# Intra-chunk score products of the gated linear recurrence: how the score bank is filled before the causal mask is applied

A Trainium2 kernel in Tile, reviewed for correctness before it was run.

## The reference

~~~python
import jax, jax.numpy as jnp
from jax import lax
import numpy as np
D_MODEL = 2048
BATCH = 1
SEQ = 128
DEPTH = 2
DEC_BATCH = 1
DEC_SEQ = 128
PAST_LEN = 128
GRID_W = 64
A_WIDTH = 1024
A_HEADS = 8
A_DK = A_WIDTH // A_HEADS
A_DV = A_WIDTH // A_HEADS
B_WIDTH = 1024
B_GROUPS = 4
B_CHUNK = 128
C_GROUPS = 4
SCAN_CHUNK = 64
D_FF = 5632
CONV_W = 3
N_HGRN_LAYERS = (DEPTH + 1) // 2
IN_WIDTH_0 = 5 * A_WIDTH + 2 * B_WIDTH
IN_SPLITS = (A_WIDTH, 2 * A_WIDTH, 3 * A_WIDTH, 4 * A_WIDTH, 5 * A_WIDTH, 5 * A_WIDTH + B_WIDTH)
EPS = 1e-6
kernel_name = 'hybrid_hgrn2_gmlp_fnet_convffn_diffusion_step'
def _rmsnorm(x, g):
    xf = x.astype(jnp.float32)
    y = xf * lax.rsqrt(jnp.mean(xf * xf, axis=-1, keepdims=True) + EPS)
    return (y * g.astype(jnp.float32)).astype(x.dtype)
def _gla_scan(q, k, v, logf, s0):
    bsz, n, h, _ = q.shape
    dv = v.shape[-1]
    nc = n // SCAN_CHUNK
    def blocks(t):
        return t.reshape(bsz, nc, SCAN_CHUNK, h, t.shape[-1]).transpose(1, 0, 3, 2, 4)
    q, k, v, logf = blocks(q), blocks(k), blocks(v), blocks(logf)
    b = jnp.cumsum(logf, axis=3)
    mid = SCAN_CHUNK // 2
    ref = b[:, :, :, mid - 1:mid, :]
    b_last = b[:, :, :, -1:, :]
    scores = jnp.einsum('nbhik,nbhjk->nbhij', q * jnp.exp(b - ref), k * jnp.exp(ref - b))
    lower = jnp.tril(jnp.ones((SCAN_CHUNK, SCAN_CHUNK), dtype=bool))
    scores = jnp.where(lower, scores, 0.0)
    o_intra = jnp.einsum('nbhij,nbhjv->nbhiv', scores, v)
    q_in = q * jnp.exp(b)
    k_out = k * jnp.exp(b_last - b)
    decay = jnp.exp(b_last[:, :, :, 0, :])
    def step(S, xs):
        qc, kc, vc, dc = xs
        o = jnp.einsum('bhik,bhkv->bhiv', qc, S)
        S = dc[..., None] * S + jnp.einsum('bhjk,bhjv->bhkv', kc, vc)
        return S, o
    s_final, o_inter = lax.scan(step, s0, (q_in, k_out, v, decay))
    o = (o_intra + o_inter).transpose(1, 0, 3, 2, 4).reshape(bsz, n, h, dv)
    return o, s_final
def _mixers_ab(h, w_in, lb_f, lb_b, gnorm, vnorm, ws, bs, w_out, s0):
    bsz, n, _ = h.shape
    f32 = jnp.float32
    proj = h @ w_in
    qa, fzf, fzb, ia, ga, ub, vb = jnp.split(proj, IN_SPLITS, axis=-1)
    def heads(t):
        return t.astype(f32).reshape(bsz, n, A_HEADS, -1)
    q = heads(jax.nn.silu(qa)) * (A_DK ** -0.5)
    v = heads(ia)
    def gates(fz, lb):
        lbh = lb.reshape(A_HEADS, A_DK)
        f = lbh + (1.0 - lbh) * jax.nn.sigmoid(heads(fz))
        return 1.0 - f, jnp.log(f)
    k_f, lf_f = gates(fzf, lb_f)
    k_b, lf_b = gates(fzb, lb_b)
    s0 = s0.astype(f32)
    o_fwd, s_fwd = _gla_scan(q, k_f, v, lf_f, s0[:, 0])
    o_rev, s_bwd = _gla_scan(jnp.flip(q, 1), jnp.flip(k_b, 1), jnp.flip(v, 1), jnp.flip(lf_b, 1), s0[:, 1])
    o_rec = _rmsnorm(o_fwd + jnp.flip(o_rev, 1), gnorm)
    out_a = (o_rec.reshape(bsz, n, A_WIDTH) * jax.nn.silu(ga.astype(f32))).astype(h.dtype)
    u = jax.nn.gelu(ub)
    vv = jax.nn.gelu(vb)
    nck = n // B_CHUNK
    cg = B_WIDTH // B_GROUPS
    vv = _rmsnorm(vv.reshape(bsz, nck, B_CHUNK, B_GROUPS, cg), vnorm.reshape(B_GROUPS, cg))
    mixed = jnp.einsum('gpq,bnqgc->bnpgc', ws, vv) + bs.T[:, :, None]
    out_b = u * mixed.reshape(bsz, n, B_WIDTH)
    out = jnp.concatenate([out_a, out_b], axis=-1) @ w_out
    return out, jnp.stack([s_fwd, s_bwd], axis=1)
def _fourier_mix(h):
    bsz, n, d = h.shape
    hf = h.astype(jnp.float32).reshape(bsz, n, C_GROUPS, d // C_GROUPS)
    return jnp.fft.fftn(hf, axes=(1, 3), norm='ortho').real.reshape(bsz, n, d).astype(h.dtype)
def _conv_ffn(h, w_up, cw, cb, w_down, n_rows):
    bsz, n, _ = h.shape
    up = (h @ w_up).reshape(bsz, n_rows, n // n_rows, 2 * D_FF)
    pad = jnp.pad(up, ((0, 0), (0, 0), (1, 1), (0, 0)))
    conv = pad[:, :, :-2] * cw[0] + pad[:, :, 1:-1] * cw[1] + pad[:, :, 2:] * cw[2] + cb
    gate, val = jnp.split(conv.reshape(bsz, n, 2 * D_FF), 2, axis=-1)
    return (jax.nn.silu(gate) * val) @ w_down
def setup_inputs(seed: int = 0) -> dict:
    key = jax.random.key(seed)
    ks = iter(jax.random.split(key, 48))
    def nrm(shape, scale):
        return scale * jax.random.normal(next(ks), shape, jnp.float32)
    def gain(shape):
        return 1.0 + 0.01 * jax.random.normal(next(ks), shape, jnp.float32)
    d = D_MODEL
    inp = {}
    inp['x_prompt'] = nrm((BATCH, SEQ, d), 1.0)
    inp['x_sample'] = nrm((DEC_BATCH, DEC_SEQ, d), 1.0)
    inp['state_l0_hgrn'] = nrm((DEC_BATCH, 2, A_HEADS, A_DK, A_DV), 0.5)
    inp['c'] = nrm((DEC_BATCH, d), 1.0)
    inp['c_ctx'] = nrm((d,), 1.0)
    inp['mod_w_0'] = nrm((d, 6 * d), 0.5 * d ** -0.5)
    inp['mod_b_0'] = nrm((6 * d,), 0.01)
    inp['norm1_0'] = gain((d,))
    inp['w_in_0'] = nrm((d, IN_WIDTH_0), d ** -0.5)
    inp['hgrn_lb'] = nrm((2, N_HGRN_LAYERS + 1, A_WIDTH), 1.0)
    inp['hgrn_gnorm_0'] = gain((A_DV,))
    inp['gmlp_vnorm_0'] = gain((B_WIDTH,))
    inp['gmlp_ws_0'] = nrm((B_GROUPS, B_CHUNK, B_CHUNK), B_CHUNK ** -0.5)
    inp['gmlp_bs_0'] = nrm((B_GROUPS, B_CHUNK), 0.1)
    inp['w_out_0'] = nrm((A_WIDTH + B_WIDTH, d), (A_WIDTH + B_WIDTH) ** -0.5)
    inp['norm2_0'] = gain((d,))
    inp['ffn_up_0'] = nrm((d, 2 * D_FF), d ** -0.5)
    inp['ffn_conv_w_0'] = nrm((CONV_W, 2 * D_FF), CONV_W ** -0.5)
    inp['ffn_conv_b_0'] = nrm((2 * D_FF,), 0.01)
    inp['ffn_down_0'] = nrm((D_FF, d), D_FF ** -0.5)
    inp['mod_w_1'] = nrm((d, 6 * d), 0.5 * d ** -0.5)
    inp['mod_b_1'] = nrm((6 * d,), 0.01)
    inp['norm1_1'] = gain((d,))
    inp['w_out_1'] = nrm((d, d), d ** -0.5)
    inp['norm2_1'] = gain((d,))
    inp['ffn_up_1'] = nrm((d, 2 * D_FF), d ** -0.5)
    inp['ffn_conv_w_1'] = nrm((CONV_W, 2 * D_FF), CONV_W ** -0.5)
    inp['ffn_conv_b_1'] = nrm((2 * D_FF,), 0.01)
    inp['ffn_down_1'] = nrm((D_FF, d), D_FF ** -0.5)
    inp['final_norm'] = gain((d,))
    return inp
def reference(x_prompt, x_sample, state_l0_hgrn, c, c_ctx,
              mod_w_0, mod_b_0, norm1_0, w_in_0, hgrn_lb, hgrn_gnorm_0, gmlp_vnorm_0, gmlp_ws_0, gmlp_bs_0,
              w_out_0, norm2_0, ffn_up_0, ffn_conv_w_0, ffn_conv_b_0, ffn_down_0,
              mod_w_1, mod_b_1, norm1_1, w_out_1, norm2_1, ffn_up_1, ffn_conv_w_1, ffn_conv_b_1, ffn_down_1,
              final_norm):
    layers = [
        {'mod_w': mod_w_0, 'mod_b': mod_b_0, 'norm1': norm1_0, 'norm2': norm2_0, 'up': ffn_up_0,
         'cw': ffn_conv_w_0, 'cb': ffn_conv_b_0, 'down': ffn_down_0, 'w_in': w_in_0, 'gnorm': hgrn_gnorm_0,
         'vnorm': gmlp_vnorm_0, 'ws': gmlp_ws_0, 'bs': gmlp_bs_0, 'w_out': w_out_0},
        {'mod_w': mod_w_1, 'mod_b': mod_b_1, 'norm1': norm1_1, 'norm2': norm2_1, 'up': ffn_up_1,
         'cw': ffn_conv_w_1, 'cb': ffn_conv_b_1, 'down': ffn_down_1, 'w_out': w_out_1},
    ]
    lb_all = jnp.cumsum(jax.nn.softmax(hgrn_lb.astype(jnp.float32), axis=1), axis=1)
    def run_trunk(x, cond, s0_list, n_rows):
        states = []
        for l in range(DEPTH):
            p = layers[l]
            mod = (jax.nn.silu(cond) @ p['mod_w'] + p['mod_b'])[:, None, :]
            sh1, sc1, g1, sh2, sc2, g2 = jnp.split(mod, 6, axis=-1)
            h = _rmsnorm(x, p['norm1']) * (1.0 + sc1) + sh1
            if l % 2 == 0:
                j = l // 2
                mix, s = _mixers_ab(h, p['w_in'], lb_all[0, j], lb_all[1, j], p['gnorm'], p['vnorm'],
                                    p['ws'], p['bs'], p['w_out'], s0_list[j])
                states.append(s)
            else:
                mix = _fourier_mix(h) @ p['w_out']
            x = x + g1 * mix
            h = _rmsnorm(x, p['norm2']) * (1.0 + sc2) + sh2
            x = x + g2 * _conv_ffn(h, p['up'], p['cw'], p['cb'], p['down'], n_rows)
        return _rmsnorm(x, final_norm), states
    zero_state = jnp.zeros((x_prompt.shape[0], 2, A_HEADS, A_DK, A_DV), jnp.float32)
    y_prompt, ctx_states = run_trunk(x_prompt, c_ctx[None, :], [zero_state] * N_HGRN_LAYERS, 1)
    state_l0_hgrn_new = ctx_states[0].astype(x_prompt.dtype)
    n_rows = x_sample.shape[1] // GRID_W
    y_sample, _ = run_trunk(x_sample, c, [state_l0_hgrn], n_rows)
    return (y_prompt, y_sample, state_l0_hgrn_new)
_first_inputs = setup_inputs
def setup_inputs(seed=0):
    import zlib
    import numpy as np
    out = dict(_first_inputs(seed))
    spreads = {}
    factors = {'state_l0_hgrn': 8.0,
     'mod_b_0': 2.721,
     'norm1_0': 6.189,
     'hgrn_gnorm_0': 8.0,
     'gmlp_vnorm_0': 8.0,
     'gmlp_bs_0': 3.723,
     'norm2_0': 8.0,
     'ffn_conv_b_0': 8.0,
     'mod_b_1': 5.163,
     'norm1_1': 8.0,
     'norm2_1': 8.0,
     'ffn_conv_b_1': 8.0,
     'final_norm': 5.667}
    for name, (base, spread) in spreads.items():
        noise = np.random.default_rng([zlib.crc32(name.encode()), seed]).standard_normal(out[name].shape)
        drawn = base * np.exp(spread * noise) if base else spread * noise
        out[name] = __import__('jax').numpy.asarray(drawn.astype(out[name].dtype))
    for name, factor in factors.items():
        out[name] = (out[name] * factor).astype(out[name].dtype)
    return out
_narrow_inputs = setup_inputs
def setup_inputs(seed=0):
    out = dict(_narrow_inputs(seed))
    wider = {'hgrn_gnorm_0': 5.19,
     'gmlp_vnorm_0': 5.93,
     'norm2_0': 4.48,
     'ffn_conv_b_0': 4.93,
     'norm1_1': 12.0,
     'norm2_1': 7.14,
     'ffn_conv_b_1': 7.34,
     'final_norm': 6.35}
    for name, times in wider.items():
        mean = out[name].mean()
        out[name] = (mean + times * (out[name] - mean)).astype(out[name].dtype)
    return out
_drawn_inputs = setup_inputs
def setup_inputs(seed=0):
    import zlib
    import numpy as np
    out = dict(_drawn_inputs(seed))
    spreads = {}
    factors = {'norm1_1': 4.024}
    for name, (base, spread) in spreads.items():
        noise = np.random.default_rng([zlib.crc32(name.encode()), seed]).standard_normal(out[name].shape)
        drawn = base * np.exp(spread * noise) if base else spread * noise
        out[name] = __import__('jax').numpy.asarray(drawn.astype(out[name].dtype))
    for name, factor in factors.items():
        out[name] = (out[name] * factor).astype(out[name].dtype)
    return out
~~~

## The kernel before

This version passed the check below.

Parts that the change does not touch are left out, as marked.

~~~python
from collections import deque
from contextlib import ExitStack
import numpy as np
import concourse.bass as bass
import concourse.tile as tile
from concourse import mybir
from concourse._compat import with_exitstack
F32 = mybir.dt.float32
F32R = mybir.dt.float32r
U8 = mybir.dt.uint8
BF16 = mybir.dt.bfloat16
AF = mybir.ActivationFunctionType
ALU = mybir.AluOpType
PSUM = bass.MemoryType.PSUM
P = 128
D = 2048
KD = D // P
T = 256
HEADS = 8
FF = 5632
NFT = FF // P
CUTS = (16, 16, 12)
EPS = 1e-6
N_SPILL = 7
C_BUFS = 4
ROWS_POOL = "rows"
SCALE_DVE = {0, 1, 2, 5, 12}
AFFINE_DVE = {3, 4, 7, 11, 15}
CHUNKS = (2, 2, 4, 4, 4)
RAW_BUFS = 4
EARLY_BUFS = 4
HL_BUFS = 3
ACC_BUFS = 4
FILL = (2, 2, 0)
JUMP = 0
U_STEP = 2
O_SCALE = lambda nc: nc.vector
BOTH = ("raw", "pieces")
SQ_DVE = 3
P_SUM = lambda nc: nc.gpsimd
SPARE = 2
THROUGH = 1
H_BUFS = 3
EARLY_DVE = (9, 11, 13)
EARLY_RATE = 0.8
SHARE_FROM = 2
EVAC_DVE = {0, 1}
FNET_MODS = (0, 1, 2, 2, 1, 2, 1, 2, 2)
U_STAT = 0
U_LAG = 6
RATES = ((0.78, 0.0), (0.88, 0.0), (0.4, 0.29), (0.65, 0.25), (0.13, 0.32))
DVE_MODS = {20, 24, 26, 28, 29, 32, 35, 36, 38, 44, 47}
MISC_BUFS = 3
C_N1, C_N2, C_FIN = (0, 32), (16, 48), 64
C_MODB = 80
C_LB = C_MODB + 2 * 96
C_GN = C_LB + 32
C_VN = C_GN + 1
N_CST = C_VN + 8
SLOT_B = (0, 1, 2, 3, 12, 13, 14, 15)
SLOT_A = (4, 5, 6, 7, 8, 9, 10, 11)
class Stream:
# ... lines 63 to 92 left out
    def run(self):
# ... lines 94 to 100 left out
        def loads():
            while state["dma"] < len(self.units):
# ... lines 103 to 110 left out
                u["tile"] = self.pools[pool].tile([P, width], F32, tag=pool, name=pool, bufs=self.bufs[pool])
# ... lines 112 to 116 left out
        def split_next():
# ... lines 118 to 121 left out
            wh = self.hl_pool.tile([P, 2, 512], F32R, tag="wh", name="wh")
            wl = self.hl_pool.tile([P, 2, 512], F32R, tag="wl", name="wl")
# ... lines 124 to 128 left out
            used(s)
            return True
        def loaded(s):
            loads()
# ... lines 133 to 199 left out
def backbone_kernel(ctx: ExitStack, tc: tile.TileContext, a: dict):
    nc = tc.nc
    const = ctx.enter_context(tc.tile_pool(name="const", bufs=1))
    raw_pool = ctx.enter_context(tc.tile_pool(name="raw", bufs=RAW_BUFS))
    hl_pool = ctx.enter_context(tc.tile_pool(name="hl", bufs=HL_BUFS))
    tmp = ctx.enter_context(tc.tile_pool(name="tmp", bufs=2))
    acc_pool = ctx.enter_context(tc.tile_pool(name="acc", bufs=ACC_BUFS, space=PSUM))
    misc_pool = ctx.enter_context(tc.tile_pool(name="misc", bufs=MISC_BUFS, space=PSUM))
    mod_pool = ctx.enter_context(tc.tile_pool(name="modacc", bufs=1, space=PSUM))
    phase = ExitStack()
    def mod_bank():
        return mod_pool.tile([P, 512], F32, tag="modacc", name="modacc")
    def misc():
        return misc_pool.tile([P, 512], F32, tag="misc", name="misc")
    def acc():
        return acc_pool.tile([P, 512], F32, tag="acc", name="acc")
    X = const.tile([P, KD, T], F32, name="X")
    HS = const.tile([P, KD, 516], F32R, name="HS")
    H = HS[:, :, 2:514]
    held = {}
    late = {}
    cst = const.tile([P, N_CST], F32, name="cst")
    mods = const.tile([P, 12, 2, KD], F32, name="mods")
    amul = const.tile([P, 2, KD], F32, name="amul")
    cs = const.tile([P, KD, 35], F32, name="cs")
    ident = const.tile([P, P], F32, name="ident")
    ones = const.tile([P, P], F32, name="ones")
    lb = const.tile([P, 2, 2, HEADS], F32, name="lb")
    ssum = const.tile([P, T], F32, name="ssum")
    rstd = const.tile([P, T], F32, name="rstd")
    st = Stream(tc, raw_pool, hl_pool)
    def open_g0():
        held["G0"] = const.tile([P, 16, 512], F32R, tag="g0", name="G0")
    def g0(i):
        return held["G0"][:, i]
    def vec(c, n=1):
        return cst[:, c : c + n]
    def setup():
        early = st.pools["early"]
        cond = early.tile([P, 2, KD], F32, tag="cond", name="cond", bufs=1)
        nc.sync.dma_start(out=cond, in_=a["cond"])
        nc.sync.dma_start(out=cst, in_=a["cst"])
        nc.sync.dma_start(out=ident, in_=a["ident"])
        for i in range(4):
            nc.sync.dma_start(out=X[:, 4 * i : 4 * i + 4], in_=a["x"][:, 4 * i : 4 * i + 4])
        nc.gpsimd.memset(cs, 0.0)
        nc.gpsimd.memset(ones, 1.0)
        raw_lb = vec(C_LB, 32).rearrange("p (d j h) -> p d j h", d=2, j=2)
        top = early.tile([P, 2, HEADS], F32, tag="lbtop", name="top", bufs=1)
        lbt = early.tile([P, 2, 2, HEADS], F32, tag="lbt", name="lbt", bufs=1)
        nc.vector.tensor_max(out=top, in0=raw_lb[:, :, 0], in1=raw_lb[:, :, 1])
        for j in range(2):
            nc.vector.tensor_sub(out=lbt[:, j], in0=raw_lb[:, :, j], in1=top)
        nc.scalar.activation(out=lbt, in_=lbt, func=AF.Exp)
        nc.vector.tensor_add(out=top, in0=lbt[:, 0], in1=lbt[:, 1])
        nc.vector.reciprocal(out=top, in_=top)
        nc.vector.tensor_mul(out=lb[:, 0], in0=lbt[:, 0], in1=top)
        nc.vector.tensor_scalar(
            out=lb[:, 1], in0=lb[:, 0], scalar1=-1.0, scalar2=1.0, op0=ALU.mult, op1=ALU.add
        )
        for g in range(2):
            nc.scalar.activation(out=cs[:, :, 3 + 4 * g], in_=cond[:, g], func=AF.Silu)
        for i in range(4):
            sq = early.tile([P, 4 * T], F32, tag="xsq", name="xsq", bufs=1)
            x4 = X[:, 4 * i : 4 * i + 4].rearrange("p k t -> p (k t)")
            nc.scalar.activation(out=sq, in_=x4, func=AF.Square)
            nc.vector.tensor_add(out=sq[:, 0:512], in0=sq[:, 0:512], in1=sq[:, 512:1024])
            if i == 0:
                nc.vector.tensor_add(out=ssum, in0=sq[:, 0:T], in1=sq[:, T:512])
            else:
                for k in range(2):
                    nc.vector.tensor_add(out=ssum, in0=ssum, in1=sq[:, k * T : (k + 1) * T])
        sum_tokens(ssum, True, True)
        norm_rows()()
    mx = {}
    def setup_mixers(pool):
        for name, shape, tag in (
            ("wsT", [P, 4, P], "wsT"),
            ("bs", [P, 4, P], "bs"),
            ("cmask", [P, 512], "E"),
        ):
            t = mx[name] = pool.tile(shape, F32, tag=tag, name=name)
            nc.sync.dma_start(out=t, in_=a[name])
        t = mx["mask"] = pool.tile([P, 512], U8, tag="mask", name="mask")
        nc.gpsimd.tensor_copy(out=t, in_=mx["cmask"])
        t = mx["zeros"] = pool.tile([P, P], F32R, tag="zeros", name="zeros")
        nc.gpsimd.tensor_scalar(out=t, in0=ident, scalar1=0.0, scalar2=None, op0=ALU.mult)
        t = mx["starts"] = pool.tile([P, T], F32, tag="starts", name="starts")
        nc.gpsimd.memset(t, 1.0)
        nc.gpsimd.memset(t.rearrange("p (c t) -> p c t", t=64)[:, :, 0:1], 0.0)
    def mod_close(ps, n, rows, store):
        ms = tmp.tile([P, 512], F32, tag="ms", name="ms", bufs=1)
        nc.scalar.copy(out=ms[:, : n * P], in_=ps[:, : n * P])
        def close():
            col = misc()
            for c in range(n):
                cc = slice(c * P, (c + 1) * P)
                nc.tensor.transpose(col[:, cc], ms[:, cc], ident)
            store(col[:, : n * P].rearrange("p (c j r) -> p r c j", j=4, r=32)[:, 0:rows])
        st.soon.append(close)
    def mod_first(kt0, n):
        ps = []
        width = n * P
        per = 2048 // width
        steps = KD // per
        def store(col):
            out = mods[:, 0:2, :, kt0 : kt0 + n]
            for g in range(2):
                nc.vector.tensor_reduce(
                    out=out[:, :, g], in_=col[:, 4 * g : 4 * g + 2], op=ALU.add, axis=mybir.AxisListType.X
                )
            bias = vec(C_MODB, 32).rearrange("p (s k) -> p s k", s=2)[:, :, kt0 : kt0 + n]
            for g in range(2):
                nc.vector.tensor_tensor(out=out[:, :, g], in0=out[:, :, g], in1=bias, op=ALU.add)
        def unit(s, u):
            def fn(raw):
                if s == 0 and u == 0:
                    ps.append(mod_bank())
                for k in range(per):
                    j = k % 4
                    nc.tensor.matmul(
                        ps[0][32 * j : 32 * j + 32, :width],
                        lhsT=cs[:, per * u + k, 3 - s : 35 - s],
                        rhs=raw[:, width * k : width * (k + 1)],
                        start=(s == 0 and u == 0 and k < 4),
                        stop=(s == 1 and u == steps - 1 and k >= per - 4),
                    )
                if s == 1 and u == steps - 1:
                    mod_close(ps[0], n, 8, store)
            return fn
        i0 = kt0 * 2
        for s in range(2):
            for u in range(steps):
                yield a["mod0"][i0 + s * steps + u], [dict(kind="raw", fn=unit(s, u))]
    def mod_section(s):
        ps = []
        begun = set()
        early_dve = [cg for cg in range(4) if 4 * s + cg in EARLY_DVE]
        on_pe = [cg for cg in range(4) if 4 * s + cg not in DVE_MODS and cg not in early_dve]
        left = [4]
        half = []
        def done(n=1):
# ... lines 342 to 361 left out
        def products(cg, u):
            def fn(raw):
# ... lines 364 to 366 left out
                for j in range(4):
                    nc.tensor.matmul(
                        ps[0][32 * j : 32 * j + 32, :],
                        lhsT=cs[:, 4 * u + j, 3 - cg : 35 - cg],
# ... lines 371 to 377 left out
        def sums(cg, u):
            def row(raw, g, h):
                if not half:
                    half.append(tmp.tile([P, 2, KD], F32, tag="half", name="half"))
                    nc.gpsimd.memset(half[0], 0.0)
                k = slice(1024 * h, 1024 * h + 1024)
                junk = late["pool"].tile([P, 1024], BF16, tag="junk", name="junk", bufs=1)
                nc.vector.scalar_tensor_tensor(
# ... lines 386 to 399 left out
        def quarters(cg, q, pair):
            def piece(raw, i):
                if "part" not in part:
                    part["part"] = held["mixers"].tile([P, 4, 2, KD], F32, tag=f"part{s}", name="part")
                t = 4 * cg + 2 * pair + i
                junk = held["mixers"].tile([P, 512], BF16, tag="junk", name="junk")
                for g in range(2):
                    nc.vector.scalar_tensor_tensor(
                        out=junk,
                        in0=raw[:, 512 * i : 512 * i + 512],
                        scalar=1.0,
                        in1=mx["rows"][:, g],
                        op0=ALU.mult,
                        op1=ALU.mult,
                        accum_out=part["part"][:, q, g, t : t + 1],
                    )
            def end():
                c = slice(4 * cg, 4 * cg + 4)
                nc.vector.tensor_reduce(
                    out=mods[:, s, :, c],
                    in_=part["part"][:, :, :, c].rearrange("p q g k -> p g k q"),
                    op=ALU.add,
                    axis=mybir.AxisListType.X,
# ... lines 423 to 426 left out
            return fn
        part = {}
        for cg in early_dve:
            for q in range(4):
# ... lines 431 to 439 left out
    def cond_rows():
        rows = late["rows"] = late["pool"].tile([P, 2, D], F32, tag="wide", name="rows", bufs=1)
# ... lines 442 to 446 left out
    def quarter_rows(q):
        st.finish_slow()
        rows = mx["rows"] = held["mixers"].tile([P, 2, 512], F32, tag="rows", name="rows")
# ... lines 450 to 488 left out
    def add_square(t):
        if t == 0:
            stat["late"] = []
        if t >= 12:
            sq = late["pool"].tile([P, T], F32, tag="sq4", name="sq4", bufs=4)
# ... lines 494 to 496 left out
        sq = tmp.tile([P, T], F32, tag="sq", name="sq")
        nc.gpsimd.tensor_tensor(out=sq, in0=X[:, t], in1=X[:, t], op=ALU.mult)
        if t == 0:
            nc.gpsimd.tensor_copy(out=ssum, in_=sq)
        else:
            nc.gpsimd.tensor_tensor(out=ssum, in0=ssum, in1=sq, op=ALU.add)
    def rsqrt_mean(sums, n, width):
        v = tmp.tile([P, width], F32, tag=f"rv{width}", name="rv")
        y = tmp.tile([P, width], F32, tag=f"ry{width}", name="ry")
        r = tmp.tile([P, width], F32, tag=f"rr{width}", name="rr")
# ... lines 507 to 517 left out
    def spread(r):
        out = []
        for g in range(r.shape[1]):
            d = tmp.tile([P, P], F32, tag="rd", name="rd", bufs=4)
# ... lines 522 to 524 left out
    def across(ps, spreads):
        for g, d in enumerate(spreads):
            nc.tensor.matmul(ps[:, g * P : (g + 1) * P], lhsT=d, rhs=ident, start=True, stop=True)
    def sum_tokens(x, first, last):
        if first:
            stat["ps"] = misc()
        for g in range(2):
            nc.tensor.matmul(
                stat["ps"][:, g : g + 1],
                lhsT=x[:, g * P : (g + 1) * P],
                rhs=ones[:, 0:1],
                start=(first and g == 0),
                stop=(last and g == 1),
                skip_group_check=True,
            )
    def statistics():
# ... lines 541 to 590 left out
    def plain_h(kt, shift):
        h = tmp.tile([P, T], F32, tag="h", name="h", bufs=H_BUFS)
        (nc.vector if kt in SCALE_DVE else nc.gpsimd).tensor_tensor(
            out=h, in0=X[:, kt], in1=rstd, op=ALU.mult
        )
        for g in range(2):
            s = slice(g * P, (g + 1) * P)
            by, on = amul[:, g, kt : kt + 1], mods[:, shift, g, kt : kt + 1]
            if kt in AFFINE_DVE:
# ... lines 600 to 607 left out
    def make_folded(kt, shift):
        h0, h1 = plain_h(kt, shift), plain_h(kt + 2, shift)
        e = tmp.tile([P, T], F32, tag="sq", name="fold")
# ... lines 611 to 614 left out
    def make_u(kt):
        u = tmp.tile([P, T], F32, tag="h", name="u", bufs=H_BUFS)
        for g in range(2):
            s = slice(g * P, (g + 1) * P)
            nc.vector.tensor_scalar(
                out=u[:, s], in0=X[:, kt, s], scalar1=amul[:, g, kt : kt + 1], scalar2=None, op0=ALU.mult
# ... lines 621 to 654 left out
    HI, LO = slice(0, T), slice(T, 512)
    def t_products(ps, wh, wl, rhs, kts, first, last):
        for j in range(4):
            b, jj = divmod(j, 2)
            c = slice(j * P, (j + 1) * P)
            for i, kt in enumerate(kts):
                for n, (w, xs) in enumerate(((wh, HI), (wh, LO), (wl, HI))):
                    nc.tensor.matmul(
                        ps[b][:, jj * T : (jj + 1) * T],
                        lhsT=w[:, i, c],
                        rhs=rhs(kt)[:, xs],
                        start=(kt == first and n == 0 and jj == 0),
                        stop=(kt == last and n == 2 and jj == 1),
                        skip_group_check=True,
                    )
    def u_products(ps, wh, wl, rhs, kts, first, last):
        for j in range(4):
            c = slice(j * P, (j + 1) * P)
            for kt in kts:
                w2 = wh[:, kt % 2, c], wl[:, kt % 2, c]
                for n, (w, x0, o0) in enumerate(((w2[0], 0, 0), (w2[0], 258, 2), (w2[1], 0, 0))):
                    nc.tensor.matmul(
                        ps[j][:, o0 : o0 + 258],
                        lhsT=w,
                        rhs=HS[:, kt, x0 : x0 + 258],
                        start=(kt == first and n == 0),
                        stop=(kt == last and n == 2),
                        skip_group_check=True,
                    )
    def n_products(ps, wh, wl, rhs, kts, first, last):
        for g in range(2):
            hi, lo = slice(g * P, (g + 1) * P), slice(T + g * P, T + (g + 1) * P)
            for i, kt in enumerate(kts):
                for n, (xs, w) in enumerate(((hi, wh), (hi, wl), (lo, wh))):
                    nc.tensor.matmul(
                        ps[g][:, :],
                        lhsT=rhs(kt)[:, xs],
# ... lines 692 to 721 left out
    def put_mixers():
        cur = {}
        class sp:
            @staticmethod
            def tile(*args, **kw):
                return held["mixers"].tile(*args, **{"bufs": 1, **kw})
        def begin():
            st.hurry()
            early.close()
            held["mixers"] = st.pools["quarter"] = phase.enter_context(tc.tile_pool(name="mixers", bufs=1))
            setup_mixers(held["mixers"])
            cur["p"] = sp.tile([P, 512], F32, tag="p", name="ptile")
            nc.gpsimd.memset(cur["p"], 0.0)
        zk = X.rearrange("p k t -> p (k t)").rearrange(
            "p (b w d h t) -> p b w d h t", b=2, w=2, d=2, h=2
# ... lines 737 to 750 left out
        def end_z(pair):
            def end(ps, spill=None):
                if pair >= 2:
                    st.until(("head", 2 * (pair - 2) + 1))
                Z, K = zk[:, pair % 2, 0], zk[:, pair % 2, 1]
# ... lines 756 to 768 left out
                def key():
                    nc.gpsimd.tensor_scalar(
                        out=K, in0=Z, scalar1=-1.0, scalar2=1.0, op0=ALU.mult, op1=ALU.add
                    )
# ... lines 773 to 777 left out
        def end_t(name, block, func):
            def end(ps, spill=None):
                if block:
                    st.until(("uses", name))
                t = cur[name] = sp.tile([P, 4, T], F32, tag=name, name=name)
# ... lines 783 to 785 left out
        def end_v(block):
            def end(ps, spill=None):
                if block:
                    st.until(("uses", "v"))
                v = cur["v"] = sp.tile([P, 2, 512], F32, tag="v", name="v")
# ... lines 791 to 800 left out
        def queue_head(pair, hh, pt):
            h = 2 * pair + hh
            c4 = h % 4
            vh = slice(c4 * P, (c4 + 1) * P)
            Z, K = zk[:, pair % 2, 0, :, hh], zk[:, pair % 2, 1, :, hh]
            q, v = cur["q"][:, c4], cur["v"]
            scale = float(P) ** -0.5
            t = {}
            def alloc(name, shape):
                t[name] = sp.tile(shape, F32, tag=name, name=name)
                return t[name]
            def chunks(x):
                return x.rearrange("p (c t) -> p c t", t=64)
            def part(g, d):
                return slice((2 * g + d) * P, (2 * g + d + 1) * P)
            def scan():
                s0 = alloc("s0", [P, 2, P])
                nc.scalar.dma_start(out=s0, in_=a["s0"][h])
                B = alloc("B", [P, 2, T])
                for d in range(2):
                    step = 1 if d == 0 else -1
                    nc.vector.tensor_tensor_scan(
                        out=B[:, d, ::step],
                        data0=mx["starts"],
                        data1=Z[:, d, ::step],
                        initial=0.0,
                        op0=ALU.mult,
                        op1=ALU.add,
                    )
            def diffs():
                Dt, E = alloc("D", [P, 2, T]), alloc("E", [P, 2, T])
                for d in range(2):
                    b = chunks(t["B"][:, d])
                    ref, end = (31, 32)[d], (63, 0)[d]
                    nc.gpsimd.tensor_tensor(
                        out=chunks(Dt[:, d]),
                        in0=b,
                        in1=b[:, :, ref : ref + 1].to_broadcast([P, 4, 64]),
                        op=ALU.subtract,
                    )
                    nc.gpsimd.tensor_tensor(
                        out=chunks(E[:, d]),
                        in0=b[:, :, end : end + 1].to_broadcast([P, 4, 64]),
                        in1=b,
                        op=ALU.subtract,
                    )
            def exps():
                nc.scalar.activation(out=Z, in_=t["D"], func=AF.Exp)
                nc.scalar.activation(out=t["D"], in_=t["D"], func=AF.Exp, scale=-1.0)
                nc.scalar.activation(out=t["E"], in_=t["E"], func=AF.Exp)
                nc.scalar.activation(out=t["B"], in_=t["B"], func=AF.Exp)
            def scaled():
                nc.gpsimd.tensor_tensor(out=t["D"], in0=K, in1=t["D"], op=ALU.mult)
                nc.gpsimd.tensor_tensor(out=t["E"], in0=K, in1=t["E"], op=ALU.mult)
                for d in range(2):
                    nc.vector.scalar_tensor_tensor(
                        out=Z[:, d], in0=q, scalar=scale, in1=Z[:, d], op0=ALU.mult, op1=ALU.mult
                    )
                for d in range(2):
                    nc.vector.scalar_tensor_tensor(
                        out=K[:, d], in0=q, scalar=scale, in1=t["B"][:, d], op0=ALU.mult, op1=ALU.mult
                    )
            def scores():
                ps, kt = misc(), misc()
                nc.tensor.matmul(ps[:, :], lhsT=mx["zeros"], rhs=H[:, 0], start=True, stop=True)
                for g in range(2):
                    for d in range(2):
                        s = slice(g * P, (g + 1) * P)
                        nc.tensor.transpose(kt[:, part(g, d)], t["E"][:, d, s], ident)
                        for ch in range(2):
                            o0 = 64 * ch
                            e, l = (0, 32) if d == 0 else (32, 0)
                            for j0, jn, i0 in ((0, 64, l), (e, 32, e)):
                                j0, i0 = o0 + j0, o0 + i0
                                nc.tensor.matmul(
                                    ps[j0 : j0 + jn, part(g, d).start + i0 : part(g, d).start + i0 + 32],
                                    lhsT=t["D"][:, d, g * P + j0 : g * P + j0 + jn],
                                    rhs=Z[:, d, g * P + i0 : g * P + i0 + 32],
                                    start=True,
                                    stop=True,
                                    skip_group_check=True,
                                )
                nc.vector.copy_predicated(out=cur["p"], mask=mx["mask"], data=ps)
                p2 = cur["p"].rearrange("p (g d t) -> p g d t", g=2, d=2)
                P_SUM(nc).tensor_tensor(
                    out=t["D"][:, 0].rearrange("p (g t) -> p g t", g=2), in0=p2[:, :, 0], in1=p2[:, :, 1], op=ALU.add
                )
                nc.scalar.copy(out=alloc("KT", [P, 512]), in_=kt)
            def states():
                u = misc(), misc()
                S1 = alloc("S1", [P, 4, P])
                S2 = alloc("S2", [P, 2, P])
                for g in range(2):
                    for d in range(2):
                        for ch in range(2):
                            if g == 1 and ch != d:
                                continue
                            c, r = part(g, d), slice(64 * ch, 64 * ch + 64)
                            nc.tensor.matmul(
                                u[ch][:, c], lhsT=t["KT"][r, c], rhs=v[r, g, vh], start=True, stop=True
                            )
                for d in range(2):
                    end = (63, 0)[d]
                    first, second = 64 * d + end, 64 * (1 - d) + end
                    B = t["B"][:, d]
                    nc.scalar.copy(out=S1[:, d], in_=u[d][:, part(0, d)])
                    nc.vector.scalar_tensor_tensor(
                        out=S1[:, 2 + d],
                        in0=t["s0"][:, d],
                        scalar=B[:, P + first : P + first + 1],
                        in1=u[d][:, part(1, d)],
                        op0=ALU.mult,
                        op1=ALU.add,
                    )
                    nc.vector.scalar_tensor_tensor(
                        out=S2[:, d],
                        in0=S1[:, d],
                        scalar=B[:, second : second + 1],
                        in1=u[1 - d][:, part(0, d)],
                        op0=ALU.mult,
                        op1=ALU.add,
                    )
                nc.scalar.dma_start(out=a["out_s"][h], in_=S2)
            def outputs():
                o = misc()
                for g in range(2):
                    seq = [(slice(0, P), t["D"][:, 0, g * P : (g + 1) * P], v[:, g, vh])]
                    for q in range(1 + g):
                        for d in range(2):
                            ch = d if q else 1 - d
                            r = slice(64 * ch, 64 * ch + 64)
                            Qi = K[:, d, g * P + r.start : g * P + r.stop]
                            seq.append((r, Qi, t["s0"][:, d] if q else t["S1"][:, 2 * g + d]))
                    for i, (r, lhsT, rhs) in enumerate(seq):
                        nc.tensor.matmul(
                            o[r, g * P : (g + 1) * P],
                            lhsT=lhsT,
                            rhs=rhs,
                            start=(i == 0),
                            stop=(i == len(seq) - 1),
                            skip_group_check=True,
                        )
                oh = pt[("oh", hh)] = sp.tile([P, T], F32, tag=f"oh{hh}", name="oh")
                nc.scalar.copy(out=oh, in_=o[:, 0:T])
                if hh == 0:
                    pt["ss"] = sp.tile([P, 4], F32, tag="oss", name="oss", bufs=2)
                sq = tmp.tile([P, T], F32, tag="sq", name="osq")
# ... lines 948 to 965 left out
            def turned():
                pt["ps"] = misc()
                for i in range(4):
                    c = slice((i % 2) * P, (i % 2 + 1) * P)
                    nc.tensor.transpose(pt["ps"][:, i * P : (i + 1) * P], pt[("oh", i // 2)][:, c], ident)
                pt["ga"] = cur["ga"]
                assert cur["ga block"] == pair // 2
            def onorm(hh):
                y = tmp.tile([P, T], F32, tag="h", name="oy", bufs=H_BUFS)
# ... lines 975 to 986 left out
        def end_vb(block):
            def end(ps, spill=None):
# ... lines 989 to 991 left out
                vv2 = sp.tile([P, 2, 512], F32, tag="vv", name="vv")
                vvs = [vv2[:, g] for g in range(2)]
                store(vv2.rearrange("p g n -> p (g n)"), ps, spill, AF.Gelu_apprx_tanh, st.tails)
                def stats(g):
                    vv = vvs[g]
                    vs = sp.tile([P, 2], F32, tag="vs", name="vs", bufs=2)
                    for i in range(2):
                        sq = tmp.tile([P, T], F32, tag="h", name="vsq", bufs=H_BUFS)
# ... lines 1000 to 1007 left out
                def mix(i):
                    m = misc()
                    gi = 2 * block + i
                    for ct in range(2):
                        for g in range(2):
                            c0 = i * T + ct * P
                            o0 = ct * T + g * P
                            nc.tensor.matmul(
                                m[:, o0 : o0 + P],
                                lhsT=vvs[g][:, c0 : c0 + P],
                                rhs=mx["wsT"][:, gi, :],
                                start=True,
                                stop=True,
                            )
                    for ct in range(2):
                        j = 2 * i + ct
                        b8 = 4 * block + j
                        y = tmp.tile([P, T], F32, tag="h", name="y", bufs=H_BUFS)
                        for g in range(2):
                            nc.vector.scalar_tensor_tensor(
                                out=y[:, g * P : (g + 1) * P],
                                in0=m[:, ct * T + g * P : ct * T + (g + 1) * P],
                                scalar=vec(C_VN + b8),
                                in1=mx["bs"][:, gi],
                                op0=ALU.mult,
                                op1=ALU.add,
                            )
                        nc.gpsimd.tensor_tensor(out=y, in0=y, in1=u4[:, j], op=ALU.mult)
                        split(g0(SLOT_B[b8]), y)
                for f, i in ((stats, 0), (stats, 1), (mix, 0), (mix, 1)):
# ... lines 1038 to 1048 left out
        spill = const.tile([P, N_SPILL, 2, 512], F32, tag="g0", name="spill")
# ... lines 1050 to 1093 left out
    def put_projection(weight, nk, rhs, sec, square, base=0, after=None, then=None):
        for cg in range(4):
# ... lines 1096 to 1098 left out
            def end(ps, cg=cg):
                st.need(("mods", sec))
                for j in range(4):
                    t = 4 * cg + j
                    for g in range(2):
                        s = slice(g * P, (g + 1) * P)
                        z = ps[j // 2][:, (j % 2) * T + g * P : (j % 2) * T + (g + 1) * P]
                        nc.vector.scalar_tensor_tensor(
# ... lines 1107 to 1131 left out
    def open_late():
        late["pool"] = st.pools["rows"] = ctx.enter_context(tc.tile_pool(name="late", bufs=2))
        late["cw"] = late["pool"].tile([P, 2 * 88 * 4], F32, name="cw", bufs=1)
        nc.sync.dma_start(out=late["cw"], in_=a["cw"])
        late["pos"] = late["pool"].tile([P, 3, P], F32, name="pos", bufs=1)
# ... lines 1137 to 1139 left out
        for i in range(3):
            z = late["pool"].tile([P, 2, 260], F32, name=f"z{i}", bufs=1)
            nc.gpsimd.memset(z, 0.0)
            late["zs"].append(z)
    def put_ffn(layer):
# ... lines 1145 to 1147 left out
        def conv(z, ft):
            c = late["pool"].tile([P, 260], F32, tag="c", name="c", bufs=C_BUFS)
# ... lines 1150 to 1161 left out
        def scaled(z, ps):
            y = late["pool"].tile([P, 516], F32, tag="gate", name="uy")[:, 0:T]
            sh = tmp.tile([P, 2], F32, tag="ush", name="ush")
# ... lines 1165 to 1184 left out
        for part, nt in enumerate(CUTS):
            for gi in range(nt // 2):
                def end(ps, gi=gi, tile0=tile0):
# ... lines 1188 to 1205 left out
                    def gate(j):
                        both = late["pool"].tile([P, 516], F32, tag="gate", name="gate")
                        sg, y = both[:, 0:260], both[:, 260:516]
                        nc.scalar.activation(out=sg[:, 0:258], in_=cv[j][:, 0:258], func=AF.Silu)
                        nc.gpsimd.tensor_tensor(
                            out=y[:, 0:P], in0=sg[:, 0:P], in1=cv[j + 2][:, 0:P], op=ALU.mult
                        )
                        nc.gpsimd.tensor_tensor(
                            out=y[:, P:T].rearrange("p (r t) -> p r t", r=2),
                            in0=rows_of(sg, 129),
# ... lines 1216 to 1233 left out
                base_up += 4
            put_projection(a["down"][layer], nt, g0, 6 * layer + 5, part == 2, base_down)
            base_down += nt
            tile0 += nt
    def put_fourier():
        d = []
        def dft(raw):
            d.append(late["pool"].tile([P, 2, 4, 256], F32R, tag="wide", name="dft", bufs=1))
# ... lines 1242 to 1244 left out
        def stage1(n):
            cg, g = divmod(n, 2)
            ps = acc()
            hi, lo = slice(g * P, (g + 1) * P), slice(T + g * P, T + (g + 1) * P)
            for k in range(4):
                for m, (xs, w) in enumerate(((hi, 0), (lo, 0), (hi, 1))):
                    nc.tensor.matmul(
                        ps[:, T * (k // 2) : T * (k // 2) + T],
                        lhsT=H[:, 4 * cg + k, xs],
                        rhs=d[0][:, w, k],
                        start=(k == 0 and m == 0),
                        stop=(k == 3 and m == 2),
                        skip_group_check=True,
                    )
            ab = late["pool"].tile([P, 516], F32, tag="gate", name="ab")
            a3 = late["pool"].tile([P, P], F32, tag="a3", name="a3")
            nc.scalar.copy(out=ab[:, 0:128], in_=ps[:, 0:128])
            nc.gpsimd.memset(ab[:, 128:129], 0.0)
            nc.scalar.copy(out=ab[:, 129:512], in_=ps[:, 129:512])
            nc.vector.tensor_copy(out=a3[:, 0:1], in_=ps[:, 128:129])
            nc.vector.tensor_copy(out=a3[:, 1:P], in_=ps[:, 1:P])
            return ab, a3
        def stage2(n, ab, a3):
# ... lines 1268 to 1276 left out
            ):
                for j, (l, w) in enumerate(parts):
                    nc.tensor.matmul(
                        y[:, i * P : (i + 1) * P],
                        lhsT=l,
# ... lines 1282 to 1284 left out
                    )
            s = slice(g * P, (g + 1) * P)
            odd = late["pool"].tile([P, 2, P], F32, tag="odd", name="odd")
            nc.scalar.copy(out=odd[:, 1], in_=y[:, 3 * P : 4 * P])
# ... lines 1289 to 1317 left out
    def finish():
        for kt in range(KD):
# ... lines 1320 to 1323 left out
            else:
                nc.scalar.mul(X[:, kt], X[:, kt], vec(C_FIN + kt))
                nc.gpsimd.tensor_tensor(out=X[:, kt], in0=X[:, kt], in1=rstd, op=ALU.mult)
            if kt % 2 == 1:
                eng = nc.sync if kt % 4 == 1 else nc.scalar
                eng.dma_start(out=a["out_y"][:, kt - 1 : kt + 1], in_=X[:, kt - 1 : kt + 1])
    early = ExitStack()
    st.pools["early"] = early.enter_context(tc.tile_pool(name="early", bufs=EARLY_BUFS))
# ... lines 1332 to 1344 left out
    mod_rate.update(raw=RATES[1][0], pieces=RATES[1][1])
    put_projection(a["w_out"][0], KD, g0, 2, True, after=reload_x, then=(C_N2[0], 4))
    mod_rate.update(raw=RATES[2][0], pieces=RATES[2][1])
    put_ffn(0)
# ... lines 1349 to 1351 left out
    mod_rate.update(raw=RATES[3][0], pieces=RATES[3][1])
    put_projection(a["w_out"][1], KD, g0, 8, True, then=(C_N2[1], 10))
    mod_rate.update(raw=RATES[4][0], pieces=RATES[4][1])
    put_ffn(1)
# ... lines 1356 to 1358 left out
def _host(inputs):
# ... lines 1360 to 1412 left out
    A = 1024
# ... lines 1414 to 1443 left out
    a["up"], a["down"] = np.stack(ups), np.stack(downs)
    a["ident"] = np.eye(P, dtype=np.float32)
    j, i = np.arange(P)[:, None], np.arange(P)[None, :]
    same = (j // 64) == (i // 64)
# ... lines 1448 to 1457 left out
_OUTS = {"out_y": (P, KD, T), "out_s": (HEADS, P, 2, P)}
def kernel(**inputs):
# ... lines 1460 to 1463 left out
    for name, v in _host(inputs).items():
        arrays[f"in_{name}"] = v
        a[name] = nc.dram_tensor(
            f"in_{name}", v.shape, mybir.dt.from_np(v.dtype), kind="ExternalInput"
        ).ap()
    for name, shape in _OUTS.items():
        a[name] = nc.dram_tensor(name, shape, F32, kind="ExternalOutput").ap()
# ... lines 1471 to 1478 left out
~~~

## The change

The score step of each recurrent head is simplified. Sixteen small block products and a zero-fill matmul are replaced by four full 128×128 products, one per token group and direction, each written to its own 128 columns of the score bank. The causal and chunk mask, applied by `copy_predicated` into the zeroed tile `p`, still selects the entries that are kept, so the `zeros` tile is no longer needed. The transposes of `E` follow in a loop of their own, and the instruction count per head drops.

~~~diff
--- before.py
+++ after.py
@@ -281,10 +281,8 @@
             t = mx[name] = pool.tile(shape, F32, tag=tag, name=name)
             nc.sync.dma_start(out=t, in_=a[name])
         t = mx["mask"] = pool.tile([P, 512], U8, tag="mask", name="mask")
         nc.gpsimd.tensor_copy(out=t, in_=mx["cmask"])
-        t = mx["zeros"] = pool.tile([P, P], F32R, tag="zeros", name="zeros")
-        nc.gpsimd.tensor_scalar(out=t, in0=ident, scalar1=0.0, scalar2=None, op0=ALU.mult)
         t = mx["starts"] = pool.tile([P, T], F32, tag="starts", name="starts")
         nc.gpsimd.memset(t, 1.0)
         nc.gpsimd.memset(t.rearrange("p (c t) -> p c t", t=64)[:, :, 0:1], 0.0)
     def mod_close(ps, n, rows, store):
@@ -861,26 +859,18 @@
                         out=K[:, d], in0=q, scalar=scale, in1=t["B"][:, d], op0=ALU.mult, op1=ALU.mult
                     )
             def scores():
                 ps, kt = misc(), misc()
-                nc.tensor.matmul(ps[:, :], lhsT=mx["zeros"], rhs=H[:, 0], start=True, stop=True)
                 for g in range(2):
+                    s = slice(g * P, (g + 1) * P)
                     for d in range(2):
-                        s = slice(g * P, (g + 1) * P)
+                        nc.tensor.matmul(
+                            ps[:, part(g, d)], lhsT=t["D"][:, d, s], rhs=Z[:, d, s], start=True, stop=True
+                        )
+                for g in range(2):
+                    s = slice(g * P, (g + 1) * P)
+                    for d in range(2):
                         nc.tensor.transpose(kt[:, part(g, d)], t["E"][:, d, s], ident)
-                        for ch in range(2):
-                            o0 = 64 * ch
-                            e, l = (0, 32) if d == 0 else (32, 0)
-                            for j0, jn, i0 in ((0, 64, l), (e, 32, e)):
-                                j0, i0 = o0 + j0, o0 + i0
-                                nc.tensor.matmul(
-                                    ps[j0 : j0 + jn, part(g, d).start + i0 : part(g, d).start + i0 + 32],
-                                    lhsT=t["D"][:, d, g * P + j0 : g * P + j0 + jn],
-                                    rhs=Z[:, d, g * P + i0 : g * P + i0 + 32],
-                                    start=True,
-                                    stop=True,
-                                    skip_group_check=True,
-                                )
                 nc.vector.copy_predicated(out=cur["p"], mask=mx["mask"], data=ps)
                 p2 = cur["p"].rearrange("p (g d t) -> p g d t", g=2, d=2)
                 P_SUM(nc).tensor_tensor(
                     out=t["D"][:, 0].rearrange("p (g t) -> p g t", g=2), in0=p2[:, :, 0], in1=p2[:, :, 1], op=ALU.add
~~~

## The check

The check is the build for the chip, then a run in the instruction-level simulator with its race detector on. The run must end, and the outputs must be finite and agree with the reference within bounds. The ways it can end:

A. it passes
B. a data race: two accesses to the same memory (SBUF, PSUM or DRAM) that nothing orders, a PSUM bank conflict among them
C. a semaphore race: a wait that different increments can meet, or an increment or clear that is not ordered with a wait and can change what the wait sees
D. deadlock or hang: instructions wait on each other for ever, whether the build finds the cycle, the simulator stops, or the run times out
E. NaN or inf turns up in an output or on the way
F. wrong values: finite, but they differ from the reference by more than the check allows
G. a read of memory that was never written or still holds another tile's data, or an access out of bounds
H. the build refuses the kernel: no space, an operand or instruction that the hardware rules do not allow, or a check of the builder such as low-precision accumulation
I. the chip stops the program with an error

## The review, before the run

**Range of the score products (least trusted).** `exps` leaves `Z = exp(b-ref)` and `D = exp(ref-b)`, and `scaled` multiplies in q and k. For d=0 the reference row is token 31 of a 64-token chunk. Queries before it have a factor above 1, and keys after it also have a factor above 1.

The removed triples `((0, 64, l), (e, 32, e))` covered queries 32–63 against all keys and queries 0–31 against keys 0–31. They never paired an early query with a late key; d=1 mirrors this. Every computed entry therefore had at most one large factor. The new `lhsT=t["D"][:, d, s], rhs=Z[:, d, s]` computes the skipped quarter and the cross-chunk blocks, where both factors are large.

Sizes follow from the inputs:
- `norm1_0` is about 6.19 and modulation adds a spread of about 0.3, so the gate pre-activation has a standard deviation near 6.4.
- The lower bound is a two-way softmax of unit normals, so its logit has deviation 1.41. Of 2048 direction-channels, about six fall below 0.02 and the smallest is near 0.01.
- At a bound of 0.02 the mean of log f is about -1.5. At 0.01 it is about -1.7.
- Half a chunk gives exponents of about 48–54, with deviation near 10. Each factor is finite in fp32, and so was every old product.
- A whole chunk (query 0, key 63) gives 94–107, with deviation near 14. The q and k factors remove only one or two.

The fp32 limit is about e^88.7. Several channels, over four chunks and many token pairs, exceed it. Those entries of `ps` become inf. Since q is a SiLU and takes both signs, +inf and -inf can meet in one sum and give NaN.

**Whether the mask rescues it.** `copy_predicated(out=cur["p"], mask=mx["mask"], data=ps)` selects rather than multiplies, so bad entries do not reach `p`. The reference masks the same overflow with `where`. Final values would probably be right. But the matmul writes non-finite numbers to PSUM and the predicated copy reads the whole bank. A run that rejects non-finite intermediates stops there. The old block structure plus zero fill has no other evident purpose: it streamed the same 512 score columns and paid for the fill as well.

**Score layout: safe.** `ps[j, i]` has keys on partitions and queries on columns, as before. `part(g, d)` gives the same column ranges, so the mask still fits. `s` is defined in both loops.

**PSUM initialisation: safe.** Four 128-column outputs cover all 512 columns and 128 partitions, so dropping the zero fill leaves nothing unwritten.

**Accumulation flags: safe.** Each product is a complete group with `start=True, stop=True` on disjoint columns. The Trainium skill's PSUM page says a first matmul clears status bits over the bank and not data, so earlier finished columns survive. `states` and `mix` already use this form.

**Slots and banks: safe.** `ps, kt = misc(), misc()` is unchanged: two of three banks of 2 KiB. Both are first written in the same order and released by the copies.

**Ordering: safe.** `P_SUM` overwrites `t["D"][:, 0]` only after the predicated copy, which depends on all four products reading D. The tracked dependencies cover this. No manual semaphore is touched.

**Removed tile: safe as far as shown.** The only shown reader of `mx["zeros"]` goes with it. SBUF use falls, and the read of `H[:, 0]` disappears, which only relaxes ordering.

**Operands: legal.** Both sides are fp32, with 128 partitions and 128 unit-stride columns.

**Numerics of kept entries: safe.** The same 128-channel fp32 sum is taken for every kept pair.

Chances: A 21%, B 1%, C 0.5%, D 1.5%, E 71%, F 2%, G 1.5%, H 1%, I 0.5%.

Forecast: E.

## The result

The version produced NaN or inf.

~~~text
NonfiniteError: misc_2085 has 145 nonfinite elements, 0.22125244140625%
~~~

## The repair

A later version passed the same check. Against the failing version:

~~~diff
--- before.py
+++ after.py
@@ -276,18 +276,20 @@
         for name, shape, tag in (
             ("wsT", [P, 4, P], "wsT"),
             ("bs", [P, 4, P], "bs"),
             ("cmask", [P, 512], "E"),
         ):
             t = mx[name] = pool.tile(shape, F32, tag=tag, name=name)
             nc.sync.dma_start(out=t, in_=a[name])
         t = mx["mask"] = pool.tile([P, 512], U8, tag="mask", name="mask")
         nc.gpsimd.tensor_copy(out=t, in_=mx["cmask"])
+        t = mx["first"] = pool.tile([P, 2, T], F32, tag="first", name="first")
+        nc.gpsimd.memset(t, 0.0)
         t = mx["starts"] = pool.tile([P, T], F32, tag="starts", name="starts")
         nc.gpsimd.memset(t, 1.0)
         nc.gpsimd.memset(t.rearrange("p (c t) -> p c t", t=64)[:, :, 0:1], 0.0)
     def mod_close(ps, n, rows, store):
         ms = tmp.tile([P, 512], F32, tag="ms", name="ms", bufs=1)
         nc.scalar.copy(out=ms[:, : n * P], in_=ps[:, : n * P])
         def close():
             col = misc()
             for c in range(n):
@@ -843,35 +845,44 @@
                         op=ALU.subtract,
                     )
             def exps():
                 nc.scalar.activation(out=Z, in_=t["D"], func=AF.Exp)
                 nc.scalar.activation(out=t["D"], in_=t["D"], func=AF.Exp, scale=-1.0)
                 nc.scalar.activation(out=t["E"], in_=t["E"], func=AF.Exp)
                 nc.scalar.activation(out=t["B"], in_=t["B"], func=AF.Exp)
             def scaled():
                 nc.gpsimd.tensor_tensor(out=t["D"], in0=K, in1=t["D"], op=ALU.mult)
+                for d in range(2):
+                    half = slice(32 * d, 32 * d + 32)
+                    nc.gpsimd.tensor_copy(
+                        out=chunks(mx["first"][:, d])[:, :, half], in_=chunks(t["D"][:, d])[:, :, half]
+                    )
                 nc.gpsimd.tensor_tensor(out=t["E"], in0=K, in1=t["E"], op=ALU.mult)
                 for d in range(2):
                     nc.vector.scalar_tensor_tensor(
                         out=Z[:, d], in0=q, scalar=scale, in1=Z[:, d], op0=ALU.mult, op1=ALU.mult
                     )
                 for d in range(2):
                     nc.vector.scalar_tensor_tensor(
                         out=K[:, d], in0=q, scalar=scale, in1=t["B"][:, d], op0=ALU.mult, op1=ALU.mult
                     )
             def scores():
                 ps, kt = misc(), misc()
                 for g in range(2):
                     s = slice(g * P, (g + 1) * P)
                     for d in range(2):
+                        c, late_half = part(g, d), slice(32 * (1 - d), 32 * (1 - d) + 32)
+                        q_late = Z[:, d, s].rearrange("p (c t) -> p c t", t=64)[:, :, late_half]
+                        out_late = ps[:, c].rearrange("p (c t) -> p c t", t=64)[:, :, late_half]
                         nc.tensor.matmul(
-                            ps[:, part(g, d)], lhsT=t["D"][:, d, s], rhs=Z[:, d, s], start=True, stop=True
+                            ps[:, c], lhsT=mx["first"][:, d, s], rhs=Z[:, d, s], start=True, stop=True
                         )
+                        nc.tensor.matmul(out_late, lhsT=t["D"][:, d, s], rhs=q_late, start=True, stop=True)
                 for g in range(2):
                     s = slice(g * P, (g + 1) * P)
                     for d in range(2):
                         nc.tensor.transpose(kt[:, part(g, d)], t["E"][:, d, s], ident)
                 nc.vector.copy_predicated(out=cur["p"], mask=mx["mask"], data=ps)
                 p2 = cur["p"].rearrange("p (g d t) -> p g d t", g=2, d=2)
                 P_SUM(nc).tensor_tensor(
                     out=t["D"][:, 0].rearrange("p (g t) -> p g t", g=2), in0=p2[:, :, 0], in1=p2[:, :, 1], op=ALU.add
                 )
~~~

## Which parts matter

Each of these was run through the same check:

- only the part of the repair at lines 285 to 285 (from `t = mx["starts"] = pool.tile([P, T], F32, tag="starts", name="starts")`) of the failing version: produced NaN or inf, as before
- the repair without its part at lines 852 to 852 (from `nc.gpsimd.tensor_tensor(out=t["E"], in0=K, in1=t["E"], op=ALU.mult)`) of the failing version: gave wrong values ("output 0 (1, 128, 2048): relative error 5.232e-01 (under 2e-2 is asked for); farthest at (0, 23, 1667): 15.501293182373047 for -12.70891284942627 / output 1 (1, 128, 2048): relative error 5.264e-01 (under 2e-2 is asked for); farthest at (0, 77, 1775): 18.86483383178711 for -7.3522210121154785 / output 2 (1, 2, 8, 128, 128): relative error 2.590e-06 (under 2e-2 is asked for); farthest at (0, 1, 1, 37, 123): 20.0911808013916 for 20.09102439880371")
- the repair without its part at lines 866 to 869 (from `nc.tensor.matmul(`) of the failing version: produced NaN or inf, as before

## Why

The fault is the new product over all pairs of a 128-token group:

`ps[:, part(g, d)], lhsT=t["D"][:, d, s], rhs=Z[:, d, s], start=True, stop=True`

At this point `Z` holds q·exp(b−ref) and `t["D"]` holds k·exp(ref−b), both per 64-token chunk. The cumulative log gate `b` falls along the scan, and `ref` is its value at the middle of the chunk. For d=0, queries in tokens 0–30 have a factor above 1 (token 31 is the reference, with a factor of 1), and keys in tokens 32–63 have a factor above 1. For d=1 the halves are exchanged.

Each factor alone stays finite. The version before built the same `Z` and `D` and passed.

The removed loop `for j0, jn, i0 in ((0, 64, l), (e, 32, e)):` never multiplied an early query by a late key. It computed late queries against all 64 keys and early queries against early keys. The rest of the bank came from the `zeros` matmul. At most one large factor entered any product.

The new matmul also forms the early-query, late-key pairs, within a chunk and across the two chunks of a group. There the positive exponents of two half chunks add. By the review's estimate, channels with a low gate bound then pass the fp32 limit near e^88.7, and the sum over channels becomes inf, or NaN if signs meet.

The tool's count fits this bank: 145 of 128 × 512 = 65536 is 0.22125244140625%. The mask drops these entries at `copy_predicated`, but the check rejects them in `misc_2085` itself.

The matmul part of the repair is what removes the non-finite values. Without it the run "produced NaN or inf, as before". Its first product uses `lhsT=mx["first"][:, d, s]`, whose late-key columns are zero, so early queries meet only early keys and late-key rows receive 0. Its second product, into `out_late`, overwrites the late-query columns with all keys. An early query never meets a late key with its real factor.

The two copies in `scaled` put the early keys into `first`. Without them the values are finite but outputs 0 and 1 have relative errors of 0.523 and 0.526, because early queries then receive only zeros. Output 2, the state, agrees to 2.590e-06, since `states` does not use the scores.

The tile and its memset cure nothing alone; that run still gave NaN or inf. By the code they are needed, since the copies never write the late halves. One memset serves every head, because each head rewrites only the early halves. The repair without the memset was not run.

This is a cure and not a silencing: the overflowing products are no longer formed, while `Z`, `D` and the mask are unchanged.

The loss of the `zeros` tile and the separate transpose loop have nothing to do with the fault. Both remain in the version that passes.

The evidence does not settle whether the 145 elements are inf or NaN, which head and channels they come from, or how they divide between same-chunk and cross-chunk pairs. Neither the tile's name nor the count alone identifies the score bank, since every `misc` tile has 65536 elements. The runs of parts and the range estimate point to it.

## On a chip

By the code the chip would form the same overflowing products in PSUM, but `copy_predicated` selects by mask and each later use shown of a `misc` bank opens with a transpose or a `start=True` matmul, so the kept scores and outputs would probably still be right. Nothing shown says that the chip raises an error for an inf or NaN in PSUM, so as far as the evidence goes only the checker objects; not run.

## The review in hindsight

The review was right. The deciding step was to read the removed triples as a set of query and key pairs, and to notice that they "never paired an early query with a late key". It then added the exponents of two half chunks and compared the sum with the fp32 limit. It also separated the masked final value, which would be finite, from the non-finite intermediate that the check refuses.

One statement was too broad. It spoke of "the skipped quarter and the cross-chunk blocks, where both factors are large". Only the early-query, late-key quarter of each cross-chunk block has two large factors. The repair still computes the other cross-chunk pairs, and it passes.

The sizes "94–107" are estimates from the input distributions. No run measured them.

## What to carry to other kernels

When small block products are merged into one full product and a mask is trusted to discard the extra entries, work out the range of the entries that were not computed before. If a product is split into two exponential factors around a reference point, list which factor exceeds 1 on each side, and check that no computed pair takes both large ones. A predicated copy keeps a bad value out of its destination but not out of the PSUM tile it reads, and this check refused the tile. Blocks that look like a slow way to do one product may be what bounds the range.
